# A change to a kernel

A Trainium2 kernel in Tile. Each change is traced through the code before it is run; then its result is given, and at the end why.

## The inputs

From the reference program:

~~~python
D_MODEL = 2048
BATCH = 1
SEQ = 512
DEPTH = 1
N_META = 16
CONV_W = D_MODEL // 2
N_CONV_GROUPS = 16
CONV_K = 3
RWKV_W = D_MODEL // 2
HEAD_N = 64
N_RWKV_HEADS = RWKV_W // HEAD_N
DECAY_LORA = 96
AAA_LORA = 96
GATE_LORA = 256
D_FF = 5632
FFN_K = 3
RMS_EPS = 1e-6
GN_EPS = 64e-5
DECAY_SCALE = math.exp(-0.5)
CONV_COLS = 3 * CONV_W
RWKV_COLS = 3 * RWKV_W + DECAY_LORA + AAA_LORA + GATE_LORA
IN_COLS = CONV_COLS + RWKV_COLS
kernel_name = "hymba_conv_rwkv7_hybrid_layer"
_drawn_inputs = setup_inputs
def setup_inputs(seed: int = 0) -> dict:
    key = jax.random.key(seed)
    ks = jax.random.split(key, 24)
    f32 = jnp.float32
    nrm = lambda k, shape, s: jax.random.normal(k, shape, f32) * s
    d = D_MODEL
    return {
        "x": nrm(ks[0], (BATCH, SEQ, d), 1.0),
        "meta_tokens": nrm(ks[1], (N_META, d), 1.0),
        "g_pre_mix": 1.0 + nrm(ks[2], (d,), 0.05),
        "w_in": nrm(ks[3], (d, IN_COLS), d ** -0.5),
        "conv_w": nrm(ks[4], (CONV_K, CONV_W), CONV_K ** -0.5),
        "mu_rwkv": jax.random.uniform(ks[5], (RWKV_COLS,), f32, 0.1, 0.9),
        "w_decay_up": nrm(ks[6], (DECAY_LORA, RWKV_W), 0.1 * DECAY_LORA ** -0.5),
        "w0": nrm(ks[7], (RWKV_W,), 0.5) - 0.5,
        "a_up": nrm(ks[8], (AAA_LORA, RWKV_W), 0.1 * AAA_LORA ** -0.5),
        "a0": nrm(ks[9], (RWKV_W,), 0.1),
        "g_up": nrm(ks[10], (GATE_LORA, RWKV_W), GATE_LORA ** -0.5),
        "k_k": 0.85 + nrm(ks[11], (RWKV_W,), 0.05),
        "k_a": 1.0 + nrm(ks[12], (RWKV_W,), 0.05),
        "r_k": nrm(ks[13], (N_RWKV_HEADS, HEAD_N), 0.1),
        "ln_x_w": 1.0 + nrm(ks[14], (RWKV_W,), 0.05),
        "ln_x_b": nrm(ks[15], (RWKV_W,), 0.02),
        "w_out": nrm(ks[16], (CONV_W + RWKV_W, d), (CONV_W + RWKV_W) ** -0.5),
        "g_post_mix": 1.0 + nrm(ks[17], (d,), 0.05),
        "g_pre_ffn": 1.0 + nrm(ks[18], (d,), 0.05),
        "w_gate_up": nrm(ks[19], (d, 2 * D_FF), d ** -0.5),
        "conv_ffn": nrm(ks[20], (FFN_K, D_FF), FFN_K ** -0.5),
        "w_down": nrm(ks[21], (D_FF, d), D_FF ** -0.5),
        "g_post_ffn": 1.0 + nrm(ks[22], (d,), 0.05),
    }
def setup_inputs(seed=0):
    import zlib
    import numpy as np
    out = dict(_drawn_inputs(seed))
    spreads = {}
    factors = {'w_decay_up': 8.0,
     'a_up': 3.415,
     'a0': 2.672,
     'k_k': 8.0,
     'ln_x_w': 3.116,
     'ln_x_b': 7.673}
    for name, (base, spread) in spreads.items():
        noise = np.random.default_rng([zlib.crc32(name.encode()), seed]).standard_normal(out[name].shape)
        drawn = base * np.exp(spread * noise) if base else spread * noise
        out[name] = __import__('jax').numpy.asarray(drawn.astype(out[name].dtype))
    for name, factor in factors.items():
        out[name] = (out[name] * factor).astype(out[name].dtype)
    return out
~~~

## The kernel

This version passes the check below. Parts that the changes do not touch are left out, as marked.

~~~python
import math
import concourse.bass as bass
import concourse.tile as tile
from concourse import mybir
F32 = mybir.dt.float32
F32R = mybir.dt.float32r
AF = mybir.ActivationFunctionType
ALU = mybir.AluOpType
AX = mybir.AxisListType
PSUM = bass.MemoryType.PSUM
DRAM = bass.MemoryType.DRAM
D = 2048
SEQ = 512
META = 16
L = SEQ + META
KT = D // 128
CW = 1024
NP = 8
C = 32
NC = 17
LP = NC * C
T0 = META - 2
TY = L - T0
FF = 5632
NF = FF // 128
GF = 4
NG = NF // GF
EPS = 1e-6
GN_EPS = 64e-5
DS = math.exp(-0.5)
COLS = {}
NCOL = 0
for _n, _w in (("g_pre", KT), ("mu", 28), ("w0", NP), ("a0", NP), ("k_k", NP), ("k_a", NP), ("r_k", NP),
               ("lnw", NP), ("lnb", NP), ("conv_w", 3 * NP), ("g_post", KT), ("g_ffn", KT),
               ("conv_ffn", 3 * NF), ("g_post_ffn", KT)):
    COLS[_n] = NCOL
    NCOL += _w
T_WD, T_AD, T_GD, T_K, T_R, T_V, T_CC, T_CH, T_CB = 0, 1, 2, 4, 12, 20, 28, 36, 44
# ... lines 39 to 51 stand in the diff
    nc = tc.nc
    V, S, G, PE, SP = nc.vector, nc.scalar, nc.gpsimd, nc.tensor, nc.sync
    from contextlib import ExitStack
    ctx = ExitStack()
    cp = ctx.enter_context(tc.tile_pool(name="cp", bufs=1))
    ap = ctx.enter_context(tc.tile_pool(name="ap", bufs=1))
    wp = ctx.enter_context(tc.tile_pool(name="wp", bufs=2))
    mp = ctx.enter_context(tc.tile_pool(name="mp", bufs=2, space=PSUM))
# ... lines 60 to 81 stand in the diff
        V.tensor_tensor(out=lo, in0=raw, in1=hi.bitcast(F32), op=ALU.subtract)
        return hi, lo
    def gemm(src, mov, spans, first=None, into=None, kept=None, parts=1):
        for ku in range(KT // 4):
            if kept is not None:
                hi, lo = kept[ku]
            else:
                hi, lo = wload(src[ku], into and into[ku]) if ku or first is None else first
            for k4 in range(4):
                k = ku * 4 + k4
                ws = slice(k4 * 128, k4 * 128 + 128)
                xh, xl = mov[k]
                for pi, (w, x) in enumerate(((hi, xh), (hi, xl), (lo, xh))):
                    for o, a, b in spans:
                        PE.matmul(o, w[:, ws], x[:, a:b], start=(k == 0 and pi == 0),
                                  stop=(k == KT - 1 and pi == 2))
                    if pi == 2 or parts == 3:
                        yield
    def run(g):
        for _ in g:
            pass
    def split(x, hi, lo, scale=None):
        if scale is None:
            S.copy(hi, x)
            V.tensor_tensor(out=lo, in0=x, in1=hi.bitcast(F32), op=ALU.subtract)
        else:
            S.activation(out=hi, in_=x, func=AF.Copy, scale=scale)
            V.scalar_tensor_tensor(out=lo, in0=x, scalar=scale, in1=hi.bitcast(F32), op0=ALU.mult, op1=ALU.subtract)
    def a_tiles(k, n):
        hi = ap.tile([128, L], F32R, name=f"ahi{k}")
        lo = ap.tile([128, L], F32R, name=f"alo{k}")
        return hi[:, :n], lo[:, :n]
    def rsqrt_guess(m, r, q):
        S.activation(out=r, in_=m, func=AF.Abs_reciprocal_sqrt)
        S.activation(out=q, in_=r, func=AF.Square)
        V.tensor_tensor(out=q, in0=m, in1=q, op=ALU.mult)
    def rms(ss, r, m, q, psp, tag, pb=2):
        n = r.shape[-1]
        ps = psp.tile([128, 512], F32, name="psn", tag=tag, bufs=pb)[:, :n]
        for i, x in enumerate(ss):
            PE.matmul(ps, ones, x, start=(i == 0), stop=(i == len(ss) - 1))
        V.tensor_scalar(out=m, in0=ps, scalar1=1.0 / D, scalar2=EPS, op0=ALU.mult, op1=ALU.add)
        rsqrt_guess(m, r, q)
        V.tensor_scalar(out=q, in0=q, scalar1=-0.5, scalar2=1.5, op0=ALU.mult, op1=ALU.add)
        V.tensor_tensor(out=r, in0=r, in1=q, op=ALU.mult)
    HL = ((0, 264), (264, 528))
# ... lines 128 to 133 stand in the diff
            G.memset(t, 0.0)
            SUV.append(t)
        AT = p1.tile([128, 2, NC, C], F32, name="AT")
        xs = []
        ss = []
        for k in range(KT):
            xr = p1.tile([128, LP], F32, name="krv"[k % 3], bufs=2)[:, :L]
            SP.dma_start(xr, I["xT"][k])
            if k == 1:
                SP.dma_start(par[:, KT:], I["par"][:, KT:])
                V.tensor_scalar(out=omu[:, :28], in0=par[:, COLS["mu"]:COLS["mu"] + 28], scalar1=-1.0, scalar2=1.0,
                                op0=ALU.mult, op1=ALU.add)
# ... lines 146 to 152 stand in the diff
            split(xr, hi, lo, pc("g_pre", k))
            xs.append((hi, lo))
            sq = p1.tile([128, LP], F32, name=("sg", "al", "t1", "t2", "t3", "Pi")[k if k < 2 else 2 + k % 4])[:, :L]
            S.activation(out=sq, in_=xr, func=AF.Square)
            if k < 2:
                ss.append(sq)
            else:
                (G, V)[k % 2].tensor_tensor(out=ss[k % 2], in0=ss[k % 2], in1=sq, op=ALU.add)
        norm1 = []
        def inproj(t, halves, into=None):
            ps = mp.tile([128, 2, 512], F32, name="mps")
            yield from gemm(I["w_in"][t], xs, [(ps[:, i, :b - a], a, b) for i, (a, b) in enumerate(halves)],
                            first if t == 0 else None, into, None, 1 if t in (T_WD, T_AD) else PARTS)
            return ps
        def evac(ps, t0, o, halves):
            rstd = norm1[0]
            if halves[0][1] - halves[0][0] == halves[1][1] - halves[1][0]:
                n = halves[0][1] - halves[0][0]
                a = halves[0][0]
                V.tensor_tensor(out=o[:, a - t0:a - t0 + 2 * n].rearrange("p (a b) -> p a b", a=2),
                                in0=ps[:, :, :n], in1=rstd[:, a:a + 2 * n].rearrange("p (a b) -> p a b", a=2),
                                op=ALU.mult)
            else:
                for i, (a, b) in enumerate(halves):
                    V.tensor_tensor(out=o[:, a - t0:b - t0], in0=ps[:, i, :b - a], in1=rstd[:, a:b], op=ALU.mult)
        def shift(ps, mi, o):
# ... lines 179 to 181 left out
            G.memset(zm[:, 0:1], 0.0)
            S.activation(out=zm[:, 1:], in_=z, func=AF.Copy, scale=pc("mu", mi))
            V.scalar_tensor_tensor(out=o, in0=z, scalar=omu[:, mi:mi + 1], in1=zm[:, :L], op0=ALU.mult, op1=ALU.add)
        def shifted(t, o):
            shift((yield from inproj(t, HL)), t, o)
        blkr = p1.tile([128, 128], F32R, name="blkr")
        V.tensor_copy(blkr, blk)
        def parts(x, hi, lo):
            split(x[:, :L], hi[:, :L], lo[:, :L])
            return hi, lo
        def blocksum(x):
            for a, b in HL:
                yield a, b, auxmm([(blkr, x[0]), (blkr, x[1])], a, b)
        def rtile(name):
            return p1.tile([128, LP], F32R, name=name)
        def auxmm(terms, a, b):
            ps = aux.tile([128, 512], F32, name="aux")
            for i, (w, x) in enumerate(terms):
                PE.matmul(ps[:, :b - a], w, x[:, a:b], start=(i == 0), stop=(i == len(terms) - 1))
# ... lines 201 to 203 left out
        def lora_in(t):
            if t == T_WD:
                wad = p1.tile(xr_shape, F32R, name="XR", bufs=2).rearrange("p a b c d -> p (a b c d)")
                wd, ad = inproj(t, HL), inproj(T_AD, HL, [
                    (wad[:, 1024 * i:1024 * i + 512], wad[:, 1024 * i + 512:1024 * i + 1024]) for i in range(KT // 4)])
                for _ in range(KT):
                    next(wd)
                    yield
                    if _ >= LAG:
                        next(ad)
                        yield
                for _ in range(max(0, LAG - LATE)):
                    next(ad)
                    yield
                ps0 = yield from wd
                rstd = p1.tile([128, L], F32, name="rstd")
                m, q = p1.tile([128, LP], F32, name="t1"), p1.tile([128, LP], F32, name="t2")
                for a, b in HL:
                    rms([x[:, a:b] for x in ss], rstd[:, a:b], m[:, a:b], q[:, a:b], aux, "aux")
                norm1.append(rstd)
# ... lines 224 to 228 left out
                S.activation(out=o, in_=o, func=AF.Tanh)
                split(o, *lox[0])
                o = tb[:, L:2 * L]
                shift((yield from ad), T_AD, o)
                split(o, *lox[1])
            else:
                o = p1.tile([128, 2 * C * C + C], F32, name="tb")[:, :L]
                yield from shifted(t, o)
                S.activation(out=o, in_=o, func=AF.Sigmoid)
                split(o, *lox[2 + t - T_GD])
        lsp = [[dp.tile([128, L], F32, name=f"l{n}{P}") for n in range(4)] for P in range(NP)]
        def lora(P, n):
# ... lines 241 to 243 left out
            raw, hi, lo = p1.tile([128, 256], F32, name="lr")[:, :m], w[:, :m], w[:, 512:512 + m]
            SP.dma_start(raw, I["lora"][P, :, 128 * n:128 * n + m])
            split(raw, hi, lo)
            terms = []
            for k in range(m // 128):
                x, ws = lox[n + k], slice(128 * k, 128 * k + 128)
                terms += [(hi[:, ws], x[0]), (hi[:, ws], x[1]), (lo[:, ws], x[0])]
            o = p1.tile([128, L], F32, name="lo")
            for a, b in HL:
                ps = auxmm(terms, a, b)
                if n < 2:
                    S.activation(out=o[:, a:b], in_=ps, func=AF.Sigmoid, bias=pc(("w0", "a0")[n], P))
# ... lines 256 to 268 left out
        def prep(P):
# ... lines 270 to 291 left out
            t1 = p1.tile([128, LP], F32, name="t1")
# ... lines 293 to 297 left out
            x = parts(t1, rtile("t3"), rtile("t2"))
            yield 0, PD1
            t2 = p1.tile([128, LP], F32, name="t2")
            for a, b, ps in blocksum(x):
                V.tensor_scalar(out=t2[:, a:b], in0=ps, scalar1=1e-24, scalar2=None, op0=ALU.max)
            t3 = p1.tile([128, LP], F32, name="t3")
# ... lines 304 to 318 left out
            br = p1.tile([128, LP], F32, name="t3")
            V.scalar_tensor_tensor(out=br[:, :L], in0=r[:, :L], scalar=pc("r_k", P), in1=k[:, :L], op0=ALU.mult, op1=ALU.mult)
            x = parts(br, rtile("t1"), rtile("t2"))
# ... lines 322 to 376 left out
        def inverse(s):
# ... lines 378 to 383 left out
            H = C // 2
            tb = p1.tile([128, 2 * C * C + C], F32, name="tb")[:NQ]
            bb, tt = tb[:, :C * C + C], tb[:, C * C:]
# ... lines 387 to 483 left out
        def head_norm(P, tags):
            def room(i, dtype=F32):
                return p1.tile([128, L if tags[i] == "lo" else LP], dtype, name=tags[i])
# ... lines 487 to 502 left out
            t1 = room(1)
# ... lines 504 to 506 left out
            t2 = room(2)
# ... lines 508 to 510 left out
            t3 = room(3)
# ... lines 512 to 515 left out
                bv = p1.tile([128, L], F32, name="lo")
# ... lines 517 to 519 left out
                g = p1.tile([128, L], F32, name="lo")
# ... lines 521 to 523 left out
            else:
                o = p1.tile([128, LP], F32, name="k", bufs=2)[:, T0:L]
                V.scalar_tensor_tensor(out=o, in0=yc[:, T0:], scalar=pc("lnb", P), in1=g[:, T0:], op0=ALU.add,
# ... lines 527 to 530 left out
        def conv(j):
            zc = p1.tile([128, TY + 2], F32, name="zm")
            evac((yield from inproj(T_CC + j, HC)), T0 - 2, zc, HC)
            zh = p1.tile([128, TY + 2], F32, name="z", bufs=2)
            evac((yield from inproj(T_CH + j, HC)), T0 - 2, zh, HC)
            G.tensor_tensor(out=zc, in0=zc, in1=zh, op=ALU.mult)
            HB = ((T0, T0 + 258), (T0 + 258, L))
            ps = yield from inproj(T_CB + j, HB)
            u = p1.tile([128, TY], F32, name="lo")
            S.activation(out=u, in_=zc[:, 0:TY], func=AF.Copy, scale=pc("conv_w", j))
            for i in (1, 2):
                V.scalar_tensor_tensor(out=u, in0=zc[:, i:i + TY], scalar=pc("conv_w", i * NP + j), in1=u,
                                       op0=ALU.mult, op1=ALU.add)
            zb = p1.tile([128, TY], F32, name="z", bufs=2)
            evac(ps, T0, zb, HB)
            G.tensor_tensor(out=u, in0=u, in1=zb, op=ALU.mult)
            if j < NP - 1:
                SP.dma_start(ysp[j], u)
# ... lines 549 to 553 left out
        def task(name, gen, after, rank):
            tasks.append([rank, name, gen, after, 0.0])
        loras = [("lora", i, n) for i in range(NP) for n in range(3)]
        for P in range(NP):
# ... lines 558 to 563 left out
            if p:
                task(("inv", s), inverse(s), [("prep", P)], 0)
                task(("ahead", s), ahead(s), [("inv", s)] + (loras if s == 0 else [("half", s - 1)]), 0)
# ... lines 567 to 569 left out
                else:
                    task(("last", 0), head_norm(P - 1, ("sg", "t1", "t2", "t3")), [("scan", s)], 2)
                    task(("last", 1), head_norm(P, ("al", "kk", "Pi", "lo")), [("scan", s)], 2)
# ... lines 573 to 579 left out
        held = None
        while tasks or any(fills) or cur:
# ... lines 582 to 585 left out
            if go:
# ... lines 587 to 591 left out
                try:
                    with tc.high_priority(offset=0 if new and t[1][0] in ("ahead", "scan") else HP):
                        cost, delay = next(t[2])
                    if t[1][0] == "scan" and ("half", t[1][1]) in st:
                        done["half", t[1][1]] = now
# ... lines 597 to 606 left out
            if cur is None:
                for q in fills:
                    if q and all(a in done for a in q[0][2]):
                        cur = q.pop(0)
                        break
            if cur is None:
                now = max(now + 0.1, min(t[4] for t in ready))
                continue
            try:
                next(cur[1])
                now += FC if cur[0][0] == "lorain" and cur[0][1] == 0 else FC / PARTS
            except StopIteration:
                done[cur[0]] = now + PO
                cur = None
        ys = []
        for i, k in enumerate(KORD):
            if k in ylast:
                yr = ylast[k]
            else:
                yr = p1.tile([128, LP], F32, name="rv"[i % 2], bufs=2)[:, :TY]
                SP.dma_start(yr, ysp[k])
# ... lines 628 to 692 stand in the diff
                mixed(ps, m, 0)
                last.append((ps, keep))
            n = 0
            res = iter(())
            for m, (ps, keep) in zip(range(KT - 3, KT), last):
                for _ in gemm(None, ys, half(ps, 1), kept=keep):
# ... lines 699 to 813 stand in the diff
    r = {}
    x = np.concatenate([A["meta_tokens"], A["x"][0]], axis=0)
    r["xT"] = x.T.reshape(KT, 128, L)
    def tiles(w):
        k, n = w.shape
        return w.reshape(k // 512, 4, 128, n // 128, 128).transpose(3, 0, 2, 1, 4).reshape(n // 128, k // 512, 128, 512)
    w = A["w_in"]
    o = 3 * CW
    def pad(a, n):
        return np.concatenate([a, np.zeros(a.shape[:-1] + (n - a.shape[-1],), a.dtype)], axis=-1)
    o3 = o + 3 * CW
    cols = [pad(w[:, o3:o3 + 96], 128), pad(w[:, o3 + 96:o3 + 192], 128), w[:, o3 + 192:o3 + 448],
            w[:, o + CW:o + 2 * CW], w[:, o:o + CW], w[:, o + 2 * CW:o + 3 * CW],
# ... lines 827 to 835 stand in the diff
    gup = A["g_up"].reshape(2, 128, NP, 128).transpose(2, 1, 0, 3).reshape(NP, 128, 256)
    r["lora"] = np.concatenate([up(A["w_decay_up"]), up(A["a_up"]), gup], axis=2)
    def col(v):
        return v.reshape(-1, 128).T
    mu = A["mu_rwkv"]
    mo = 3 * CW
    mus = [pad(mu[mo:mo + 96], 128), pad(mu[mo + 96:mo + 192], 128), mu[mo + 192:],
           mu[CW:2 * CW], mu[:CW], mu[2 * CW:3 * CW]]
    r["par"] = np.concatenate([col(v) for v in (
        A["g_pre_mix"], np.concatenate(mus), A["w0"], A["a0"], A["k_k"], A["k_a"], A["r_k"].reshape(-1), A["ln_x_w"],
        A["ln_x_b"], A["conv_w"].reshape(-1), A["g_post_mix"], A["g_pre_ffn"], A["conv_ffn"].reshape(-1),
        A["g_post_ffn"])], axis=1)
    f = np.float32
    pi = np.arange(128)[:, None]
    s = pi % 32
    t = np.arange(32)[None, :]
    isk = (pi // 32) % 2 == 0
    gm = np.concatenate([((s < t) & isk), s <= t], axis=1)
    am = s < t
    blk = (pi // 64) == (np.arange(128)[None, :] // 64)
    sm = np.broadcast_to((np.arange(LP) % C != 0)[None, :], (128, LP))
    r["cst"] = np.concatenate([np.ones((128, 128)), blk, gm, am, sm], axis=1).astype(f)
    return {k: np.ascontiguousarray(v) for k, v in r.items()}
def kernel(**inputs):
    import numpy as np
    import concourse.bacc as bacc
    from concourse.bass_utils import run_bass_kernel_spmd
    arrays = layout(np, inputs)
    nc = bacc.Bacc("TRN2", target_bir_lowering=False, num_devices=1, dynamic_dma_scratch_size=1024)
    I = {k: nc.dram_tensor(k + "_dram", v.shape, mybir.dt.from_np(v.dtype), kind="ExternalInput").ap()
         for k, v in arrays.items()}
    out = nc.dram_tensor("out_dram", (KT, 128, SEQ), F32, kind="ExternalOutput").ap()
    with tile.TileContext(nc, schedule_with_timeline_sim=True) as tc:
        hymba(tc, I, out)
    r = run_bass_kernel_spmd(nc, [{k + "_dram": v for k, v in arrays.items()}], core_ids=[0])
    got = np.asarray(r.results[0]["out_dram"])
    return np.ascontiguousarray(got.reshape(D, SEQ).T)[None]
~~~

## The check

Each version is built for the chip and then run in the instruction-level simulator with its race detector on. The run must end, and the outputs must be finite and agree with the reference within bounds. A version can fail by a data race, a semaphore race, a deadlock, NaN or inf, wrong values, a read of memory that it has not written, or a refusal by the build. The simulator fills memory that was never written with NaN and refuses most reads of bytes that still belong to an earlier tile. Tile gives a tile its slot at its first write; tiles of one tag take their slots in the order in which the code first writes them, while other ready work may be reordered; a deadlock over slots is found when the kernel is built. The race detector takes semaphore waits and drains, with what follows from them, as order. Queue order serves between TensorE's matmuls and transposes, except in the row-tile case below; on another engine it does not order a compute instruction's write after an earlier compute instruction's read, whatever the distance. It also counts as data races, when nothing orders them, two engines on one PSUM bank and 32-partition quadrant, reads included; two matmuls from different row tiles of one tiling mode into one bank and quadrant; and two Pool instructions in which different Q7 cores both read or both write the same 16 partitions, the cores being counted from each operand's start partition. A wait on an engine's compute instruction covers its earlier compute instructions. Most reads of SBUF or PSUM bytes last written under another tensor's name are refused, padding included.

## Change 1, to the kernel above

~~~diff
--- before.py
+++ after.py
@@ -39,13 +39,15 @@
 NT_IN = 52
 KORD = (0, 1, 2, 3, 4, 5, 6, 8, 9, 10, 11, 12, 13, 14, 15, 7)
 HP = 2000
+HW = 264
 D1, D2, D3, F3 = 1.8, 1.92, 2.05, 0.8
 NS, NSE, NDE, ND, SD = 3.0, 3.42, 8.0, 8.15, 19.28
 PD1, PD2, PD3 = 4.69, 14.27, 1.82
 ID, LD, PO, FC = 37.04, 4.5, 7.0, 0.68
 LAG, LATE = 7, 6
 PARTS = 3
-N1, N2, N5 = 9, 5, 20
+N1, N2 = 9, 5
+N5 = 20
 N4 = 2
 GSUMS = ((0, 4, 8), (0, 2, 4, 8, 10))
 def hymba(tc, I, out, ysp=None):
@@ -60,22 +62,17 @@
     dp = ctx.enter_context(tc.tile_pool(name="dp", bufs=1, space=DRAM))
     par = cp.tile([128, NCOL], F32, name="par")
     SP.dma_start(par[:, :KT], I["par"][:, :KT])
-    cst = cp.tile([128, 256 + 64 + 32 + LP], F32, name="cst")
+    ones = cp.tile([128, 128], F32, name="ones")
     z0 = cp.tile([128, 1], F32, name="z0")
     V.memset(z0, 0.0)
     S.activation(out=z0, in_=z0, func=AF.Copy, scale=1.0)
-    ones = cst[:, 0:128]
-    blk = cst[:, 128:256]
-    gmask = cst[:, 256:320]
-    amask = cst[:, 320:352]
-    smask = cst[:, 352:352 + LP]
     omu = cp.tile([128, 28 + NP], F32, name="omu")
     def pc(n, i):
         return par[:, COLS[n] + i:COLS[n] + i + 1]
     if ysp is None:
         ysp = dp.tile([KT, 128, TY], F32, name="ysp")
     def wload(src, into=None):
-        raw = wp.tile([128, 512], F32, name="raw", bufs=3)
+        raw = wp.tile([128, 2 * HW], F32, name="raw", bufs=3)[:, :512]
         SP.dma_start(raw, src)
         hi, lo = into or (wp.tile([128, 512], F32R, name="whi", bufs=3), wp.tile([128, 512], F32R, name="wlo", bufs=3))
         S.copy(hi, raw)
@@ -128,6 +125,11 @@
     HY = ((0, 258), (258, TY))
     with tc.tile_pool(name="p1", bufs=1) as p1, tc.tile_pool(name="aux", bufs=2, space=PSUM) as aux, \
             tc.tile_pool(name="st", bufs=2, space=PSUM) as stp, tc.manual_schedule(engines={mybir.EngineType.PE}):
+        cst = p1.tile([128, 128 + 64 + 32 + LP], F32, name="cst")
+        blk = cst[:, 0:128]
+        gmask = cst[:, 128:192]
+        amask = cst[:, 192:224]
+        smask = cst[:, 224:224 + LP]
         SUV = []
         for i in range(3):
             t = p1.tile([128, 2, 2, 64], F32, name=f"SUV{i}")
@@ -146,7 +148,8 @@
                 V.tensor_scalar(out=omu[:, 28:], in0=par[:, COLS["k_a"]:COLS["k_a"] + NP], scalar1=-1.0, scalar2=1.0,
                                 op0=ALU.mult, op1=ALU.add)
             if k == 2:
-                SP.dma_start(cst, I["cst"])
+                SP.dma_start(ones, I["cst"][:, :128])
+                SP.dma_start(cst, I["cst"][:, 128:])
             if k == 0:
                 first = wload(I["w_in"][0][0])
             hi, lo = a_tiles(k, L)
@@ -628,65 +631,72 @@
             hi, lo = a_tiles(i, TY)
             split(yr, hi, lo)
             ys.append((hi, lo))
-    with tc.tile_pool(name="p2", bufs=2) as p2, tc.tile_pool(name="ps2", bufs=1, space=PSUM) as ps2:
-        h = p2.tile([128, KT, TY], F32, name="h", bufs=1)
-        def squares(ss, x, m, n_last=1):
-            n = x.shape[-1]
-            sq = ss if m == 0 else p2.tile([128, TY], F32, name="sq")[:, :n]
-            S.activation(out=sq, in_=x, func=AF.Square)
-            if 0 < m < KT - n_last:
-                G.tensor_tensor(out=ss, in0=ss, in1=sq, op=ALU.add)
-            return sq
-        def halves(name):
-            return [p2.tile([128, b - a], F32, name=f"{name}{i}", bufs=1) for i, (a, b) in enumerate(HY)]
-        def rms2(ss, r, tag="d"):
+    with tc.tile_pool(name="p2", bufs=1) as p2, tc.tile_pool(name="ps2", bufs=1, space=PSUM) as ps2:
+        WB = {"R": 5, "H": 2, "O": 3}
+        h = p2.tile([128, KT, TY], F32, name="acc", bufs=1)
+        hsp = dp.tile([KT, 128, SEQ], F32, name="hsp")
+        def small(n=HW, dtype=F32):
+            return p2.tile([128, HW], dtype, name="q", bufs=8)[:, :n]
+        def wide(name="raw"):
+            if name == "raw":
+                return wp.tile([128, 2 * HW], F32, name="raw", bufs=3)
+            return p2.tile([128, 2 * HW], F32, name=name, bufs=1)
+        def big(tag, dtype=F32R):
+            return p2.tile([128, 1024], dtype, name=tag, bufs=WB[tag])
+        def rms2(ss, r):
             n = r.shape[-1]
-            m, q = (p2.tile([128, TY], F32, name="ta")[:, :n] for _ in range(2))
-            rms(ss, r, m, q, ps2, tag)
-        ss, r1, ss2, r2 = halves("ss"), halves("ra"), halves("sb"), halves("rb")
-        hs = [a_tiles(m, TY) for m in range(KT)]
+            rms(ss, r, small(n), small(n), ps2, "d")
+        def by_half(t):
+            return [t[:, i * HW:i * HW + b - a] for i, (a, b) in enumerate(HY)]
+        ss, r1 = by_half(wide("hxh")), by_half(wide("hxl"))
+        hs = [a_tiles(m, 2 * HW) for m in range(KT)]
+        WIN = ((0, 258), (256, TY))
         sq = [None, None]
         def mixed(ps, m, i):
             a, b = HY[i]
-            sq[i] = squares(ss[i], ps[i][:, :b - a], m)
-            S.activation(out=h[:, m, a:b], in_=ps[i][:, :b - a], func=AF.Copy, scale=pc("g_post", m))
-        def residual(i):
+            x = ps[i][:, :b - a]
+            sq[i] = ss[i] if m == 0 else small(b - a)
+            S.activation(out=sq[i], in_=x, func=AF.Square)
+            if 0 < m < KT - 1:
+                G.tensor_tensor(out=ss[i], in0=ss[i], in1=sq[i], op=ALU.add)
+            S.activation(out=h[:, m, a:b], in_=x, func=AF.Copy, scale=pc("g_post", m))
+        def wait_t4(tt, m):
+            return tt[:, 2, m, 0], tt[:, 2, m, 1]
+        def residual(i, tt):
             a, b = HY[i]
+            c, d = WIN[i]
             for m in range(KT):
-                xr = p2.tile([128, 264], F32, name="xr", bufs=12)[:, :b - a]
+                xr = small(b - a)
                 SP.dma_start(xr, I["xT"][m, :, T0 + a:T0 + b])
-                hm = p2.tile([128, 264], F32, name="xr", bufs=12)[:, :b - a]
+                hm = small(b - a)
                 V.tensor_tensor(out=hm, in0=h[:, m, a:b], in1=r1[i], op=ALU.mult)
                 G.tensor_tensor(out=h[:, m, a:b], in0=hm, in1=xr, op=ALU.add)
-                split(h[:, m, a:b], hs[m][0][:, a:b], hs[m][1][:, a:b], pc("g_ffn", m))
+                hi, lo = act(tt, m, i)
+                split(h[:, m, c:d], hi, lo, pc("g_ffn", m))
+                if i:
+                    SP.dma_start(hsp[m], h[:, m, 2:])
                 yield
+        def act(tt, m, i):
+            if i and m < KT // 2:
+                return [x[:, :258] for x in wait_t4(tt, m)]
+            return [x[:, i * HW:i * HW + 258] for x in hs[m]]
         def half(ps, i):
             a, b = HY[i]
             return [(ps[i][:, :b - a], a, b)]
-        def ups():
-            t = mp.tile([128, 2, 512], F32, name="mps")
-            return [t[:, i] for i in range(2)], ps2.tile([128, 512], F32, name="u", bufs=2)
-        def kept_weights():
-            return [(p2.tile([128, SEQ], F32R, name="hhi", bufs=8), p2.tile([128, SEQ], F32R, name="hlo", bufs=8))
-                    for _ in range(KT // 4)]
-        def products(f, ps, pu):
-            yield from gemm(I["w_gate"][f], hs, [half(ps, i)[0] for i in range(2)])
-            yield from gemm(I["w_up"][f], hs, [(pu, 2, TY)])
         for m in range(KT - 3):
             t = mp.tile([128, 2, 512], F32, name="mps")
             ps = [t[:, i] for i in range(2)]
             run(gemm(I["w_out"][m], ys, [half(ps, i)[0] for i in range(2)]))
             for i in range(2):
                 mixed(ps, m, i)
-        acc = p2.tile([128, KT, SEQ], F32R, name="acc", bufs=1)
+        kw = p2.tile([128, 3, 4, 2, 512], F32R, name="tt", bufs=1)
         with tc.manual_schedule(engines={mybir.EngineType.PE}):
             last = []
-            for m in range(KT - 3, KT):
-                if m == KT - 3:
-                    keep = kept_weights()
+            for n, m in enumerate(range(KT - 3, KT)):
+                keep = [(kw[:, n, ku, 0], kw[:, n, ku, 1]) for ku in range(KT // 4)]
+                if n == 0:
                     ps = [ps2.tile([128, 512], F32, name="u", bufs=2) for _ in range(2)]
                 else:
-                    keep = [tuple(acc[:, ((m - KT + 2) * 4 + ku) * 2 + j] for j in range(2)) for ku in range(KT // 4)]
                     t = mp.tile([128, 2, 512], F32, name="mps")
                     ps = [t[:, i] for i in range(2)]
                 run(gemm(I["w_out"][m], ys, half(ps, 0), into=keep))
@@ -699,115 +709,271 @@
                     n += 1
                     if n == N1:
                         rms2([ss[0], sq[0]], r1[0])
-                        res = residual(0)
+                        res = residual(0, None)
                     if n % 2 == 0:
                         next(res, None)
                 mixed(ps, m, 1)
             run(res)
-            f0 = ups()
-            keep = [kept_weights() for _ in range(2)]
+            tt = p2.tile([128, 3, KT // 2, 2, 260], F32R, name="tt", bufs=1)
+            rb = wide("rb")
+            rw = [rb[:, i * HW:i * HW + 258] for i in range(2)]
+            def load(src):
+                raw = big("R", F32)
+                SP.dma_start(raw, src)
+                return raw
+            def parted(raw, hi=None, lo=None):
+                hi, lo = hi or [big("H")], lo or [big("O")]
+                n = 1024 // len(hi)
+                for i, x in enumerate(hi):
+                    S.copy(x, raw[:, i * n:i * n + n])
+                n = 1024 // len(lo)
+                for i, x in enumerate(lo):
+                    hn = len(hi) * n // 1024
+                    hp = hi[0][:, i * n:i * n + n] if len(hi) == 1 else hi[i]
+                    V.tensor_tensor(out=x, in0=raw[:, i * n:i * n + n], in1=hp.bitcast(F32), op=ALU.subtract)
+                def at(parts, c):
+                    n = 1024 // len(parts)
+                    return parts[c // n][:, c % n:c % n + 128]
+                return lambda c: at(hi, c), lambda c: at(lo, c)
+            def standard(outs, w, m0, x, first, last):
+                for j in range(KT // 2):
+                    for pi, (p, q) in enumerate(((0, 0), (0, 1), (1, 0))):
+                        for o, i, c in outs:
+                            PE.matmul(o, w[p](128 * j), x(m0 + j, i)[q][:, c:258], start=(first and j == 0 and pi == 0),
+                                      stop=(last and j == KT // 2 - 1 and pi == 2))
+                    yield
+            def x_of(m, i):
+                return act(tt, m, i)
+            t = mp.tile([128, 2, 512], F32, name="mps")
+            u0 = ps2.tile([128, 512], F32, name="u", bufs=2)
+            f0 = [t[:, i, :258] for i in range(2)], [u0[:, i * 256:i * 256 + 256] for i in range(2)]
+            ws = []
+            for b in range(4):
+                raw = load(I["w_gu"][0, b])
+                two = lambda n: [wp.tile([128, 512], F32R, name=n, bufs=3) for _ in range(2)]
+                hi = None if b < 2 else [big("R")] if b == 2 else two("whi")
+                lo = None if b < 3 else two("wlo")
+                ws.append(parted(raw, hi, lo))
             res = iter(())
-            for i, ((a, b), (c, d)) in enumerate(zip(HY, ((2, 258), (258, TY)))):
-                gg = gemm(I["w_gate"][0], hs, half(f0[0], i), **{("into", "kept")[i]: keep[0]})
-                gu = gemm(I["w_up"][0], hs, [(f0[1][:, c - 2:d - 2], c, d)], **{("into", "kept")[i]: keep[1]})
-                for n, _ in enumerate(zip(gg, gu)):
-                    if i == 0 and n == N2:
-                        rms2([ss[1], sq[1]], r1[1])
-                        res = residual(1)
-                    next(res, None)
-                run(gu)
+            n = 0
+            for i in range(2):
+                for b in range(4):
+                    o = (f0[b // 2][i], i, 2 * (b // 2))
+                    for _ in standard([o], ws[b], KT // 2 * (b % 2), x_of, b % 2 == 0, b % 2 == 1):
+                        if i == 0 and n == N2:
+                            rms2([ss[1], sq[1]], r1[1])
+                            res = residual(1, tt)
+                        n += 1
+                        next(res, None)
                 run(res)
-            f1 = ups()
-            for n, _ in enumerate(products(1, *f1)):
-                for i, (a, b) in enumerate(HY):
+            H = KT // 2
+            def sums():
+                for j in range(H):
+                    g0, g1 = pc("g_ffn", j), pc("g_ffn", H + j)
+                    w = [slice(c, d) for c, d in WIN]
+                    b11 = small(258)
+                    S.activation(out=b11, in_=h[:, j, w[0]], func=AF.Copy, scale=g0)
+                    t1 = small(258)
+                    V.scalar_tensor_tensor(out=t1, in0=h[:, j, w[1]], scalar=g0, in1=b11, op0=ALU.mult,
+                                           op1=ALU.subtract)
+                    split(t1, *[x[:, HW:HW + 258] for x in hs[j]])
+                    yield
+                    t2 = small(258)
+                    V.scalar_tensor_tensor(out=t2, in0=h[:, H + j, w[1]], scalar=g1, in1=t1, op0=ALU.mult,
+                                           op1=ALU.subtract)
+                    split(t2, *[tt[:, 0, j, p, :258] for p in range(2)])
+                    yield
+                    t3 = small(258)
+                    G.tensor_tensor(out=t3, in0=t2, in1=b11, op=ALU.subtract)
+                    split(t3, *[tt[:, 1, j, p, :258] for p in range(2)])
+                    yield
+            def last_sum():
+                for j in range(H):
+                    t2 = small(258)
+                    V.tensor_tensor(out=t2, in0=tt[:, 0, j, 0, :258].bitcast(F32), in1=tt[:, 0, j, 1, :258].bitcast(F32),
+                                    op=ALU.add)
+                    t4 = small(258)
+                    V.scalar_tensor_tensor(out=t4, in0=h[:, H + j, 0:258], scalar=pc("g_ffn", H + j), in1=t2,
+                                           op0=ALU.mult, op1=ALU.subtract)
+                    split(t4, *[tt[:, 2, j, p, :258] for p in range(2)])
+            t = mp.tile([128, 2, 512], F32, name="mps")
+            f1 = [t[:, i, :258] for i in range(2)], [ps2.tile([128, 512], F32, name=n, bufs=2)[:, :256] for n in "ud"]
+            sb = [wide() for _ in range(2)]
+            n = 0
+            su = sums()
+            for b in range(4):
+                w = parted(load(I["w_gu"][1, b]))
+                outs = [(f1[b // 2][i], i, 2 * (b // 2)) for i in range(2)]
+                for _ in standard(outs, w, KT // 2 * (b % 2), x_of, b % 2 == 0, b % 2 == 1):
                     if n < KT:
-                        sq[i] = squares(ss2[i], h[:, n, a:b], n)
+                        for i, (c, d) in enumerate(HY):
+                            acc_, e = sb[n % 2], (G, V)[n % 2]
+                            x = acc_[:, c:d] if n < 2 else small(d - c)
+                            S.activation(out=x, in_=h[:, n, c:d], func=AF.Square)
+                            if n > 1:
+                                e.tensor_tensor(out=acc_[:, c:d], in0=acc_[:, c:d], in1=x, op=ALU.add)
                     if n == N5:
-                        rms2([ss2[i], sq[i]], r2[i])
-        hid = {}
-        def gateup(f):
-            ps, pu = f0 if f == 0 else f1 if f == 1 else ups()
-            if f > 1:
-                run(products(f, ps, pu))
-            zg = p2.tile([128, TY], F32, name="ta")
-            for i, (a, b) in enumerate(HY):
-                V.tensor_tensor(out=zg[:, a:b], in0=ps[i][:, :b - a], in1=r2[i], op=ALU.mult)
-            u = p2.tile([128, SEQ], F32, name="sq")
-            S.activation(out=u, in_=zg[:, 0:SEQ], func=AF.Copy, scale=pc("conv_ffn", f))
-            for i in (1, 2):
-                V.scalar_tensor_tensor(out=u, in0=zg[:, i:i + SEQ], scalar=pc("conv_ffn", i * NF + f), in1=u,
-                                       op0=ALU.mult, op1=ALU.add)
-            S.activation(out=u, in_=u, func=AF.Silu)
-            for i, (a, b) in enumerate(((2, 258), (258, TY))):
-                G.tensor_tensor(out=u[:, a - 2:b - 2], in0=u[:, a - 2:b - 2], in1=r2[i][:, 2 - 2 * i:], op=ALU.mult)
-            V.tensor_tensor(out=u, in0=u, in1=pu, op=ALU.mult)
-            hi = p2.tile([128, SEQ], F32R, name="hhi", bufs=8)
-            lo = p2.tile([128, SEQ], F32R, name="hlo", bufs=8)
-            split(u, hi, lo)
-            hid[f] = (hi, lo)
-        acc = p2.tile([128, KT, SEQ], F32, name="acc", bufs=1)
-        def down(g, a, b, after, keep=None, kept=None):
-            for m in range(KT):
-                hi, lo = kept[m] if kept else wload(I["w_down"][g, m], keep and keep[m])
-                pd = ps2.tile([128, 512], F32, name="u" if b - a < SEQ and m % 2 else "d", bufs=2)[:, :b - a]
-                for i in range(GF):
-                    xh, xl = hid[g * GF + i]
-                    ws = slice(i * 128, i * 128 + 128)
-                    for pi, (w, x) in enumerate(((hi, xh), (hi, xl), (lo, xh))):
-                        PE.matmul(pd, w[:, ws], x[:, a:b], start=(i == 0 and pi == 0), stop=(i == GF - 1 and pi == 2))
-                if g == 0:
-                    S.copy(acc[:, m, a:b], pd)
+                        for i, (c, d) in enumerate(HY):
+                            rms2([x[:, c:d] for x in sb], rb[:, i * HW + 2 * i:i * HW + 2 * i + d - c])
+                        V.tensor_copy(rb[:, HW:HW + 2], rb[:, 256:258])
+                    n += 1
+                    next(su, None)
+            hid = {}
+            def gated(f, zg, ups):
+                z3 = zg.rearrange("p (i t) -> p i t", i=2)
+                r3 = rb.rearrange("p (i t) -> p i t", i=2)
+                G.tensor_tensor(out=z3[:, :, :258], in0=z3[:, :, :258], in1=r3[:, :, :258], op=ALU.mult)
+                u = wide()
+                u3 = u[:, :SEQ].rearrange("p (i t) -> p i t", i=2)
+                S.activation(out=u3, in_=z3[:, :, 0:256], func=AF.Copy, scale=pc("conv_ffn", f))
+                for i in (1, 2):
+                    V.scalar_tensor_tensor(out=u3, in0=z3[:, :, i:i + 256], scalar=pc("conv_ffn", i * NF + f), in1=u3,
+                                           op0=ALU.mult, op1=ALU.add)
+                S.activation(out=u[:, :SEQ], in_=u[:, :SEQ], func=AF.Silu)
+                G.tensor_tensor(out=u3, in0=u3, in1=r3[:, :, 2:258], op=ALU.mult)
+                for i in range(2):
+                    V.tensor_tensor(out=u3[:, i], in0=u3[:, i], in1=ups[i], op=ALU.mult)
+                if f % GF < 3:
+                    hi, lo = (wp.tile([128, 512], F32R, name=n, bufs=3) for n in ("whi", "wlo"))
                 else:
-                    V.tensor_tensor(out=acc[:, m, a:b], in0=acc[:, m, a:b], in1=pd, op=ALU.add)
-                after(m)
-        for g in range(NG):
-            for i in range(GF):
-                gateup(g * GF + i)
-            if g:
-                down(g - 1, 0, SEQ, lambda m: None)
-        HS = SEQ // 2
-        keep = [a_tiles(m, SEQ) for m in range(KT)]
-        ss3, r3 = halves("ss"), halves("ra")
-        sqs = [None, None]
-        def square(i):
-            a, b = i * HS, i * HS + HS
-            def f(m):
-                if i == 0 and m == 2:
-                    V.tensor_scalar(out=z0, in0=acc[:, 0, 0:1], scalar1=0.0, scalar2=1.0, op0=ALU.mult, op1=ALU.add)
-                    S.activation(out=z0, in_=z0, func=AF.Abs_reciprocal_sqrt)
-                if m == 0:
-                    sqs[i] = [ss3[i][:, :HS]]
-                x = squares(ss3[i][:, :HS], acc[:, m, a:b], m, 1 + i)
-                if m >= KT - 1 - i:
-                    sqs[i].append(x)
-                S.activation(out=acc[:, m, a:b], in_=acc[:, m, a:b], func=AF.Copy, scale=pc("g_post_ffn", m))
-            return f
-        def finish(i, m, n):
-            a, b = i * HS, i * HS + HS
-            o = acc[:, m:m + n, a:b]
-            V.tensor_tensor(out=o, in0=o, in1=r3[i][:, :HS].unsqueeze(1).to_broadcast([128, n, HS]), op=ALU.mult)
-            e = G if m in GSUMS[i] else V
-            e.tensor_tensor(out=o, in0=o, in1=h[:, m:m + n, 2 + a:2 + b], op=ALU.add)
-        def store(i, m, n):
-            a, b = i * HS, i * HS + HS
-            SP.dma_start(out[m:m + n, :, a:b].rearrange("m p t -> p m t"), acc[:, m:m + n, a:b])
-        with tc.manual_schedule(engines={mybir.EngineType.PE}):
-            down(NG - 1, 0, HS, square(0), keep=keep)
-        with tc.manual_schedule(engines={mybir.EngineType.PE, mybir.EngineType.DVE}):
-            second = square(1)
-            def after(m):
-                second(m)
-                if m == N4:
-                    rms2(sqs[0], r3[0][:, :HS], "u")
-                if N4 < m <= N4 + 8:
-                    finish(0, 2 * (m - N4 - 1), 2)
-                    if (m - N4) % 2 == 0:
-                        store(0, 2 * (m - N4 - 2), 4)
-            down(NG - 1, HS, SEQ, after, kept=keep)
-            rms2(sqs[1], r3[1][:, :HS], "u")
-            for m in range(0, KT, 2):
-                finish(1, m, 2)
-                store(1, m, 2)
+                    hi, lo = (p2.tile([128, 2 * HW], F32R, name=n, bufs=1)[:, :SEQ] for n in ("hxh", "hxl"))
+                split(u[:, :SEQ], hi, lo)
+                hid[f] = (hi, lo)
+            def plain(f, ps, pu):
+                zg = wide()
+                for i in range(2):
+                    S.copy(zg[:, i * HW:i * HW + 258], ps[i])
+                gated(f, zg, pu)
+            plain(0, *f0)
+            plain(1, *f1)
+            last_sum()
+            X11 = [[x[:, :258] for x in hs[j]] for j in range(H)]
+            X21 = [[x[:, :258] for x in hs[H + j]] for j in range(H)]
+            X22 = [[x[:, HW:HW + 258] for x in hs[H + j]] for j in range(H)]
+            X1 = [[x[:, HW:HW + 258] for x in hs[j]] for j in range(H)]
+            X2, X3, X4 = ([[tt[:, n, j, p, :258] for p in range(2)] for j in range(H)] for n in range(3))
+            def seven(f):
+                a21, a22, a11, a12 = (load(I["w_gu"][f, b]) for b in (2, 3, 0, 1))
+                s1, s2, s4 = (big("R", F32) for _ in range(3))
+                V.tensor_tensor(out=s1, in0=a21, in1=a22, op=ALU.add)
+                V.tensor_tensor(out=s2, in0=s1, in1=a11, op=ALU.subtract)
+                s3 = a21
+                G.tensor_tensor(out=s3, in0=a11, in1=a21, op=ALU.subtract)
+                V.tensor_tensor(out=s4, in0=a12, in1=s2, op=ALU.subtract)
+                t = mp.tile([128, 2, 512], F32, name="mps")
+                x, y = t[:, 0, :258], t[:, 1, :258]
+                z = ps2.tile([128, 512], F32, name="u", bufs=2)[:, :258]
+                zg = wide()
+                def product(o, raw, b, first):
+                    hi, lo = parted(raw)
+                    for j in range(H):
+                        for q in range(2):
+                            PE.matmul(o, hi(128 * j), b[j][q], start=(first and j == 0 and q == 0), stop=False)
+                    for j in range(H):
+                        PE.matmul(o, lo(128 * j), b[j][0], start=False, stop=j == H - 1)
+                def kept(o):
+                    c = small(258)
+                    S.copy(c, o)
+                    return c
+                product(x, a11, X11, True)
+                m1 = kept(x)
+                product(y, s1, X1, True)
+                m5 = kept(y)
+                product(x, s2, X2, False)
+                u2 = kept(x)
+                product(y, s4, X22, False)
+                V.tensor_tensor(out=zg[:, HW:HW + 258], in0=u2, in1=y, op=ALU.add)
+                product(x, s3, X3, False)
+                c22 = small(258)
+                V.tensor_tensor(out=c22, in0=m5, in1=x, op=ALU.add)
+                product(z, a12, X21, True)
+                V.tensor_tensor(out=zg[:, :258], in0=m1, in1=z, op=ALU.add)
+                product(x, a22, X4, False)
+                gated(f, zg, (x[:, 2:], c22[:, 2:]))
+            acc = p2.tile([128, KT, SEQ], F32, name="acc", bufs=1)
+            def down(g, a, b, after, ws):
+                for m in range(KT):
+                    if m % 2 == 0:
+                        w = ws(m // 2)
+                    pd = ps2.tile([128, 512], F32, name="u" if b - a < SEQ and m % 2 else "d", bufs=2)[:, :b - a]
+                    for i in range(GF):
+                        xs_ = hid[g * GF + i]
+                        for pi, (p, q) in enumerate(((0, 0), (0, 1), (1, 0))):
+                            PE.matmul(pd, w[p](512 * (m % 2) + 128 * i), xs_[q][:, a:b], start=(i == 0 and pi == 0),
+                                      stop=(i == GF - 1 and pi == 2))
+                    if g == 0:
+                        S.copy(acc[:, m, a:b], pd)
+                    else:
+                        V.tensor_tensor(out=acc[:, m, a:b], in0=acc[:, m, a:b], in1=pd, op=ALU.add)
+                    after(m)
+            for f in range(2, NF):
+                seven(f)
+                if f % GF == 0:
+                    g = f // GF - 1
+                    down(g, 0, SEQ, lambda m: None, lambda n: parted(load(I["w_down"][g, n])))
+            HS = SEQ // 2
+            wd = []
+            def last_w(n):
+                if n == len(wd):
+                    raw = load(I["w_down"][NG - 1, n])
+                    if n < 2:
+                        wd.append(parted(raw))
+                    else:
+                        two = [a_tiles(2 * n + i, SEQ) for i in range(2)]
+                        wd.append(parted(raw, *zip(*two)))
+                return wd[n]
+            halves = (HS, SEQ), (0, HS)
+            hl = p2.tile([128, KT, SEQ], F32, name="tt", bufs=1)
+            s3_, r3_ = wide(), wide()
+            ss3, r3 = ([t[:, i * HW:i * HW + HS] for i in range(2)] for t in (s3_, r3_))
+            sqs = [None, None]
+            def square(i):
+                a, b = halves[i]
+                def f(m):
+                    if i == 0 and m == 2:
+                        V.tensor_scalar(out=z0, in0=acc[:, 0, a:a + 1], scalar1=0.0, scalar2=1.0, op0=ALU.mult,
+                                        op1=ALU.add)
+                        S.activation(out=z0, in_=z0, func=AF.Abs_reciprocal_sqrt)
+                    if m == 0:
+                        sqs[i] = [ss3[i]]
+                    x = ss3[i] if m == 0 else small(HS)
+                    S.activation(out=x, in_=acc[:, m, a:b], func=AF.Square)
+                    if 0 < m < KT - 1 - i:
+                        G.tensor_tensor(out=ss3[i], in0=ss3[i], in1=x, op=ALU.add)
+                    if m >= KT - 1 - i:
+                        sqs[i].append(x)
+                    S.activation(out=acc[:, m, a:b], in_=acc[:, m, a:b], func=AF.Copy, scale=pc("g_post_ffn", m))
+                return f
+            def finish(i, m, n):
+                a, b = halves[i]
+                o = acc[:, m:m + n, a:b]
+                V.tensor_tensor(out=o, in0=o, in1=r3[i].unsqueeze(1).to_broadcast([128, n, HS]), op=ALU.mult)
+                e = G if m in GSUMS[i] else V
+                e.tensor_tensor(out=o, in0=o, in1=hl[:, m:m + n, a:b], op=ALU.add)
+            def store(i, m, n):
+                a, b = halves[i]
+                SP.dma_start(out[m:m + n, :, a:b].rearrange("m p t -> p m t"), acc[:, m:m + n, a:b])
+            def rms3(i):
+                n = HS
+                rms(sqs[i], r3[i], small(n), small(n), ps2, "u")
+            down(NG - 1, *halves[0], square(0), last_w)
+            for m in range(0, KT, 4):
+                SP.dma_start(hl[:, m:m + 4], hsp[m:m + 4].rearrange("m p t -> p m t"))
+            with tc.manual_schedule(engines={mybir.EngineType.DVE}):
+                second = square(1)
+                def after(m):
+                    second(m)
+                    if m == N4:
+                        rms3(0)
+                    if N4 < m <= N4 + 8:
+                        finish(0, 2 * (m - N4 - 1), 2)
+                        if (m - N4) % 2 == 0:
+                            store(0, 2 * (m - N4 - 2), 4)
+                down(NG - 1, *halves[1], after, last_w)
+                rms3(1)
+                for m in range(0, KT, 2):
+                    finish(1, m, 2)
+                    store(1, m, 2)
     ctx.close()
 def layout(np, inp):
     A = {k: np.asarray(v) for k, v in inp.items()}
@@ -827,9 +993,9 @@
             w[:, CW:2 * CW], w[:, 2 * CW:3 * CW], w[:, :CW]]
     r["w_in"] = tiles(np.concatenate(cols, axis=1))
     r["w_out"] = tiles(A["w_out"].reshape(KT, 128, D)[list(KORD)].reshape(D, D))
-    r["w_gate"] = tiles(A["w_gate_up"][:, :FF])
-    r["w_up"] = tiles(A["w_gate_up"][:, FF:])
-    r["w_down"] = A["w_down"].reshape(NG, GF, 128, KT, 128).transpose(0, 3, 2, 1, 4).reshape(NG, KT, 128, 512)
+    r["w_gu"] = A["w_gate_up"].reshape(2, KT // 2, 128, 2, NF, 128).transpose(4, 3, 0, 2, 1, 5).reshape(NF, 4, 128, 1024)
+    r["w_down"] = A["w_down"].reshape(NG, GF, 128, KT // 2, 2, 128).transpose(0, 3, 2, 4, 1, 5).reshape(
+        NG, KT // 2, 128, 1024)
     def up(w):
         w = w.reshape(-1, NP, 128).transpose(1, 0, 2)
         return np.concatenate([w, np.zeros((NP, 128 - w.shape[1], 128), w.dtype)], axis=1)
~~~

### Trace

1. The hunks, in order.
- Constants: `HW = 264` added; N1, N2, N5 keep their values.
- Constant pool: `cst` leaves `cp`, `ones` stays there as its own tile; `raw` in `wload` becomes a 528-column tile cut to 512.
- `p1`: `cst` without its first 128 columns, views shifted by 128.
- k == 2: two loads in place of one.
- Second phase: new tags `q` (8), `raw` (3), `hxh`, `hxl`, `rb` (1), `R` (5), `H` (2), `O` (3), `tt` (1), `acc` (1); DRAM tile `hsp`; the residual writes two 258-column windows; kept w_out weights move to `tt`.
- Gate/up: f 0 and 1 standard, f 2 to 43 by a seven-product scheme (`seven`).
- Down projection with 1024-column weights; last pass through `hl`.
- Layout: `w_gu`, and `w_down` in pairs.

2. Constants split. The host `cst` row is ones 128, blk 128, gm 64, am 32, sm LP. The load `I["cst"][:, 128:]` has 128+64+32+544 columns, equal to the new tile, and the views start at 0, 128, 192, 224. Each view's bytes are written by that load; `ones` is written by the other, before `rms` uses it. Closed.

3. Space in the second phase, bytes per partition. `cp`: par 304 columns = 1216, ones 512, omu about 160, z0 about 32: 1920. `ap`: 32 tiles of 2112 = 67584. `wp`: 6336 + 6144 + 6144 = 18624. `p2`: acc 32896, q 8448, three wides 6336, R 20480, H 8192, O 12288, tt 49920 (kw is 49152, hl 32768) = 138560. Total 226688. The 224 KiB of a partition are 229376, and the kernel asks for a DMA scratch of 1024, which would leave 228352 if that is the whole carveout. It fits by 1664 on that reading. A sixth `R` tile would not fit.

4. PSUM. `mps` is two banks by two buffers, `u` two, `d` two: eight. `u0` holds two groups in one bank, columns 0:256 and 256:512. Does the second start spoil the first? The Trainium skill's PSUM page says that a first matmul clears bits, not data, over the bank. For i = 0 the group (b 2 and 3) is stopped before i = 1 starts its own, so the first sum stands. For f1 the two up groups are interleaved, but lie in a `u` and a `d` tile. Closed.

5. Residual and windows. For i = 0, `split(h[:, m, 0:258])` writes hs columns 0:258. For i = 1, a:b is 258:514, and the window 256:514 reads two columns from the i = 0 pass. Values go to `tt[:, 2, m]` for m < 8 and to hs columns 264:522 for m >= 8. N1 = 9 starts residual(0); even n from 10 to 48 gives 20 steps for 16. residual(1) starts at trip 5 and has 27 steps left in the first 32 trips. The new hs tiles wait for ys, whose last readers are w_out matmuls that need nothing from the residual. `tt` waits likewise for `kw`. No cycle.

6. f0 weights. b = 0, 1 take H and O twice; b = 2 takes R for hi and the third O; b = 3 takes two whi and two wlo. R is written as raw0, raw1, raw2, hi2, raw3: five tiles, and the raws are released after their splits. `at` returns slices of 128 inside 512 or 1024 columns. Legal and placeable.

7. f1, sums and norms. `sb` takes two of three `raw` slots; squares for n = 0 and 1 go into them, later ones are added. At n = 20 both halves are summed into rb 0:258 and 266:522, then 264:266 is copied from 256:258, so both windows are written. `b11` lives over three steps; live `q` tiles stay under eight, and each of their readers is free to run. `last_sum` overwrites `tt[:, 2]` only after the f1 reads, which Tile orders. h is read before `acc` takes its slot. Closed.

8. `seven(2)`, slots of `R`. The line `a21, a22, a11, a12 = (load(I["w_gu"][f, b]) for b in (2, 3, 0, 1))` first writes four R tiles. `V.tensor_tensor(out=s1, in0=a21, in1=a22, op=ALU.add)` writes a fifth. Then `V.tensor_tensor(out=s2, in0=s1, in1=a11, op=ALU.subtract)` writes a sixth, with `"R": 5`. Which of the five can be released before it?
- s1 is an input of this very instruction.
- a11 is an input of this very instruction.
- a12 is read by `V.tensor_tensor(out=s4, in0=a12, in1=s2, ...)`, which needs s2.
- a21 becomes s3 in place and is released only after `product(x, s3, X3, False)` has split it.
- a22 is released only after `product(x, a22, X4, False)` has split it.

9. Can the splits of s3 or a22 run ahead of s2 and free a slot? The subtraction for s3 needs only a11 and a21. But each `parted(raw)` writes a `big("H")` tile. The H tiles of one `seven` are first written in the order a11, s1, s2, s4, s3, a12, a22. The first two can be filled, multiplied and released. The third is `S.copy` from s2, which has no slot. The tile for s3 is fifth and that for a22 seventh, and tiles of one tag are first written in code order. `O` has the same order. So neither split passes the one of s2.

10. Could earlier R tiles matter? Those of f0 and f1 are all released once their splits, and for hi2 its matmuls, are done; freeing them gives at most the five slots already counted. The same demand of six comes at every f from 2 to 43. The cycle is s2 waits for an R slot; the slot waits for s2's own inputs, for s4, or for splits behind s2's split. No schedule avoids it.

11. Algebra of `seven`. x: a11·X11, then s2·X2 added and later s3·X3. y: s1·X1, then s4·X22. z: a12·X21. The top of window 0 is m1 + z, the gate of window 1 is u2 + y, where y includes m5. c22 = m5 + x. Then a22·X4 completes the up of window 0. `X1 = X12 - X11`, `X2 = X22 - X1`, `X3 = X22 - X12` and `X4 = X21 - X2` are wanted; `t3 = t2 - b11` gives X22 - X12 and t4 gives X21 - X2. The sums agree. Each Vector instruction has at most one PSUM input, and the Pool ones have none, as the PSUM page requires.

12. Hidden tiles and down. For f = 4, `gated` wants a fourth whi tile while hid[0..2] hold three. Their readers are the matmuls of down(0), which come after those of seven(4) on TensorE but do not read hid[4], so this wait alone would be met. The last pass takes a_tiles from 4 up and stores disjoint halves; `hl` follows `tt` after the last X reads. Nothing further closes a cycle.

13. Weighing. The only fault found is the sixth live `R` tile in `seven`. It is certain on every schedule and is met when the build allocates slots, before any value is computed. Step 3 makes a refusal for space unlikely, though the margin is thin. The forecast is a deadlock over slots, found by the build at f = 2, on the write of s2.

Verdict before the run: it deadlocks (chance of passing: 4 in 100).

### Result

The version deadlocked.

~~~text
DeadlockException: Deadlock detected!
Tile tt_27342 (needed by I-27704, InstDMACopy from kernel.py::961) is waiting for a slot of tag 'tt' (without tag= or offset=, a tile's tag is its name) of pool 'p2' (bufs=1); all of that tag's slots are held by tt_13780.
Tile R_14677 (needed by I-14680, InstTensorTensor from kernel.py::859) is waiting for a slot of tag 'R' (without tag= or offset=, a tile's tag is its name) of pool 'p2' (bufs=5); all of that tag's slots are held by R_14668, R_14670, R_14672, R_14674, R_14676.
If the tiles on a line above must be live at the same time, raise bufs= for their tag or give some of them another tag.
  line 1034, in kernel: with tile.TileContext(nc, schedule_with_timeline_sim=True) as tc:
~~~

## Trying a fix

Steps 8 to 10 found this fault: R_14677 is s2, and R_14668, 14670, 14672, 14674 and 14676 are a21, a22, a11, a12 and s1. The wait of tt_27342, the later `hl`, for tt_13780 only follows, since the blocked `seven` still reads that tile.

~~~diff
--- before.py
+++ after.py
@@ -855,10 +855,8 @@
             def seven(f):
                 a21, a22, a11, a12 = (load(I["w_gu"][f, b]) for b in (2, 3, 0, 1))
-                s1, s2, s4 = (big("R", F32) for _ in range(3))
+                s1, s4 = (big("R", F32) for _ in range(2))
                 V.tensor_tensor(out=s1, in0=a21, in1=a22, op=ALU.add)
-                V.tensor_tensor(out=s2, in0=s1, in1=a11, op=ALU.subtract)
                 s3 = a21
                 G.tensor_tensor(out=s3, in0=a11, in1=a21, op=ALU.subtract)
-                V.tensor_tensor(out=s4, in0=a12, in1=s2, op=ALU.subtract)
                 t = mp.tile([128, 2, 512], F32, name="mps")
                 x, y = t[:, 0, :258], t[:, 1, :258]
@@ -880,4 +878,7 @@
                 product(y, s1, X1, True)
                 m5 = kept(y)
+                s2 = s1
+                V.tensor_tensor(out=s2, in0=s1, in1=a11, op=ALU.subtract)
+                V.tensor_tensor(out=s4, in0=a12, in1=s2, op=ALU.subtract)
                 product(x, s2, X2, False)
                 u2 = kept(x)
~~~

After the splits of s1, s2 overwrites s1 in place, so five R tiles suffice. The splits of a11 and s1 take the first two H tiles; s3 and s2 are then the last readers of a11, whose slot goes to s4. Products, sums and space stay as they were. The in-place write must wait for both splits, which Tile orders. The remaining risk is a fault in the last pass or in the values that the deadlock hid. Chance of passing: 84 in 100.

The patched version stopped with an error in the simulator.

~~~text
RuntimeError: I-14749: start=False matmul into mps_14680 outside an open accumulation group in that PSUM bank (none started, already stopped, or the data belongs to another group): missing start=True?
~~~

### A second try, on top of the first

The first fault is gone: slot allocation ends, and a fault that the deadlock hid now shows in the simulator. `mps_14680` is the two-bank tile of `seven` behind x and y. `product` ends each product with `stop=j == H - 1`. After a11·X11 the group in x is closed, yet `product(x, s2, X2, False)` goes on with `start=False`; in code order its first matmul, likely I-14749, is the first such one. The same slip stands in the calls for s4, s3 and a22, although step 11 found the sums right. This repair is to give every start=False matmul an open group. Leaving groups open would mean reading x and y inside them, which this simulator may also refuse. So each product becomes a complete group, and Vector adds the partial sums in SBUF.

~~~diff
--- before.py
+++ after.py
@@ -863,9 +863,9 @@
                 z = ps2.tile([128, 512], F32, name="u", bufs=2)[:, :258]
                 zg = wide()
-                def product(o, raw, b, first):
+                def product(o, raw, b):
                     hi, lo = parted(raw)
                     for j in range(H):
                         for q in range(2):
-                            PE.matmul(o, hi(128 * j), b[j][q], start=(first and j == 0 and q == 0), stop=False)
+                            PE.matmul(o, hi(128 * j), b[j][q], start=(j == 0 and q == 0), stop=False)
                     for j in range(H):
                         PE.matmul(o, lo(128 * j), b[j][0], start=False, stop=j == H - 1)
@@ -874,22 +874,26 @@
                     S.copy(c, o)
                     return c
-                product(x, a11, X11, True)
+                product(x, a11, X11)
                 m1 = kept(x)
-                product(y, s1, X1, True)
+                product(y, s1, X1)
                 m5 = kept(y)
                 s2 = s1
                 V.tensor_tensor(out=s2, in0=s1, in1=a11, op=ALU.subtract)
                 V.tensor_tensor(out=s4, in0=a12, in1=s2, op=ALU.subtract)
-                product(x, s2, X2, False)
-                u2 = kept(x)
-                product(y, s4, X22, False)
-                V.tensor_tensor(out=zg[:, HW:HW + 258], in0=u2, in1=y, op=ALU.add)
-                product(x, s3, X3, False)
+                product(x, s2, X2)
+                u2 = small(258)
+                V.tensor_tensor(out=u2, in0=m1, in1=x, op=ALU.add)
+                V.tensor_tensor(out=m5, in0=m5, in1=u2, op=ALU.add)
+                product(y, s4, X22)
+                V.tensor_tensor(out=zg[:, HW:HW + 258], in0=m5, in1=y, op=ALU.add)
+                product(x, s3, X3)
                 c22 = small(258)
                 V.tensor_tensor(out=c22, in0=m5, in1=x, op=ALU.add)
-                product(z, a12, X21, True)
+                V.tensor_tensor(out=u2, in0=u2, in1=x, op=ALU.add)
+                product(z, a12, X21)
                 V.tensor_tensor(out=zg[:, :258], in0=m1, in1=z, op=ALU.add)
-                product(x, a22, X4, False)
-                gated(f, zg, (x[:, 2:], c22[:, 2:]))
+                product(x, a22, X4)
+                V.tensor_tensor(out=u2, in0=u2, in1=x, op=ALU.add)
+                gated(f, zg, (u2[:, 2:], c22[:, 2:]))
             acc = p2.tile([128, KT, SEQ], F32, name="acc", bufs=1)
             def down(g, a, b, after, ws):
~~~

Every product now starts and stops its own group, so no start=False matmul lies outside one. u2 gathers a11·X11, s2·X2, s3·X3 and a22·X4; m5 plus u2 serves y and c22, so the four outputs keep their terms. The q tiles stay four per f, and each Vector add reads at most one PSUM input. Tile orders each restart of x or y behind its reads. A later hidden fault in the last pass is the remaining risk. Chance of passing: 86 in 100.

The patched version passed the check.

The run confirms that the build finds a slot for every tile and that each product as its own group gives values within bounds; the patched version was not run on a chip. It cures both faults for the check. It gives up adding across products in PSUM: all four of those sums are now made by Vector adds that write to SBUF, which is four Vector adds more per `seven`. It also gives up forming s2 and s4 before the first products. Whether this simulator refuses a read of an open group was not tested.

## Why change 1 failed

Tiles of one tag are first written in code order, which is from the stated check, and a slot comes free only after its tile's last use. Before the change the second phase formed no sums of weight tiles: each raw tile was only split.

The runs showed a second fault, which the deadlock hid. In this kernel the simulator takes a `start=False` matmul only into a group that is open in that bank, and a group ends at `stop=True`. Before the change, `gemm` and `down` started and stopped once per output span, so no group was resumed. `product` stopped at every call and then went on in x and y.

The Trainium skill's PSUM page says that on trn2 the flag for the last matmul has no observable effect and that the written bits stay set until the next first matmul over that bank and quadrant. x and y lie in separate banks, so nothing printed cleared the bits between their products. By that page the resumed sums would have been added as step 11 has them; this second refusal is the simulator's.

On a chip. The build stops while the instructions are being ordered, so no program exists and nothing reaches a chip.

The trace in hindsight. The trace reached the cause of the deadlock; steps 8 and 9 decided it and hold. It missed the second fault: step 11 follows the sums through x and y but does not ask whether the group is still open when a product resumes it. Recounted: 226688 bytes in all, 1664 left on step 3's reading, 20 residual steps, 27 from trip 5 on. Step 3 rested on a guess that the scratch takes only 1024 bytes; the patched version keeps those tags and counts and builds, so the space fits. Step 12's readings of `whi` and `hl` are borne out likewise: the patched version has the same lines there and finishes. Step 1 lists `raw` and `acc` among the new tags, but both tags stood before the change; nothing in the forecast rests on that.

To carry over. When a change derives sums from loaded tiles under one tag, list the live tiles at each first write, inputs of the writing instruction included, and compare with bufs. A tile freed only by a later split does not help if that split's own tag is taken in code order behind the blocked one. Where several products add into one PSUM tile, check the start and stop flags across the calls as well as the algebra.
